# A change to a kernel

A Trainium2 kernel in raw Bass. Each change is traced through the code before it is run; then its result is given, and at the end why.

## The inputs

From the reference program:

~~~python
D_MODEL = 1024
BATCH = 1
SEQ = 512
DEPTH = 2
N_MEM = 256
N_MIXERS = 2
N_A = (DEPTH + 1) // 2
N_B = DEPTH // 2
MIX_WIDTH = D_MODEL
MEM_HEADS = 4
MEM_HEAD_DIM = MIX_WIDTH // 4 // MEM_HEADS
MEM_WIDTH = MEM_HEADS * MEM_HEAD_DIM
MIXER_WIDTH = MIX_WIDTH - MEM_WIDTH
GLA_HEADS = 4
GLA_DV = MIXER_WIDTH // GLA_HEADS
GLA_DK = GLA_DV // 2
GLA_HK = GLA_HEADS * GLA_DK
GLA_GATE_RANK = 16
GLA_GATE_TAU = 16.0
GLA_CHUNK = 64
GLA_IN = 2 * GLA_HK + MIXER_WIDTH + GLA_GATE_RANK + MEM_WIDTH + MIX_WIDTH
DIL_GROUPS = ((128, 1), (512, 4), (2048, 16))
DIL_HEADS = 6
DIL_HEAD_DIM = MIXER_WIDTH // DIL_HEADS
DIL_IN = len(DIL_GROUPS) * 3 * MIXER_WIDTH + MEM_WIDTH + MIX_WIDTH
ROPE_THETA = 500000.0
ROPE_DIM = DIL_HEAD_DIM // 4
NORM_EPS = 1e-6
GRID_W = 64
CTX_LEN = 256
MIX_WIDTH_2 = D_MODEL
NA_HEADS = 6
NA_HEAD_DIM = 64
NA_WIDTH = NA_HEADS * NA_HEAD_DIM
NA_WIN_H = 8
NA_WIN_W = 16
NA_QBLOCK = 16
NA_STRIP = NA_QBLOCK + NA_WIN_W
DIFF_HEADS = 4
DIFF_QK_DIM = 48
def setup_inputs(seed=0):
    out = dict(first_inputs(seed))
    for name, value in second_inputs(seed + 1).items():
        if name != "x":
            out[name + "_2"] = value
    return out
def setup_inputs(seed=0):
    import zlib
    import numpy as np
    out = dict(_drawn_inputs(seed))
    spreads = {}
    factors = {'mem_norm_w': 8.0,
     'norm_w': 2.84,
     'b_gate': 2.716,
     'gla_norm_w': 5.555,
     'na_rpb_2': 8.0,
     'diff_lk2_2': 8.0,
     'conv_b_2': 6.689,
     'conv_ln_b_2': 8.0}
    for name, (base, spread) in spreads.items():
        noise = np.random.default_rng([zlib.crc32(name.encode()), seed]).standard_normal(out[name].shape)
        drawn = base * np.exp(spread * noise) if base else spread * noise
        out[name] = __import__('jax').numpy.asarray(drawn.astype(out[name].dtype))
    for name, factor in factors.items():
        out[name] = (out[name] * factor).astype(out[name].dtype)
    return out
~~~

## The kernel

This version passes the check below. Parts that the changes do not touch are left out, as marked.

~~~python
from contextlib import ExitStack
import itertools
import math
import numpy as np
import concourse.bass as bass
from concourse import mybir
ALU = mybir.AluOpType
ACT = mybir.ActivationFunctionType
F32 = mybir.dt.float32
I32 = mybir.dt.int32
F32R = mybir.dt.float32r
AX_X = mybir.AxisListType.X
AX_XY = mybir.AxisListType.XY
P = 128
D = 1024
KT = D // P
T = 512
TT = T // P
NMEM = 256
CT = NMEM // P
EPS = 1e-6
BANK = 512
BANKS = 8
WCOLS = 512
WSLOTS = 3
WNARROW = 384
MODC = 384
MODS = 3 * D // MODC
GROUP = 32
GROUPS = P // GROUP
UNITS = 4
B_UNITS = 6
HT_BANKS = 5
DEPTH = 3
YO_SPLITS = {4: ((0, 0), (0, 1)), 5: ((0, 3),), 6: ((0, 2), (1, 0)), 7: ((1, 1), (1, 3)), 8: ((1, 2),)}
YO_ROWS = (((0, 3), (6, 8)), ((3, 6),))
MH, MD = 4, 64
GH, GK, GV = 4, 96, 192
GCHUNK = 64
GRANK = 16
GTAU = 16.0
BH, BD = 6, 128
BG = 3
DIL = 4
NH, ND = 6, 64
GRID_W, GRID_H = 64, 8
NQB = 4
STRIP = 32
DH, DD, DV = 4, 48, 96
DPAD = 64
CW = 256
CF = CW // P
TAPS = 31
HALO = TAPS // 2
ROW = T + NMEM + 3 * HALO
KEYS = T + NMEM
NEG = -1e30
C_NK, C_NV, C_DK, C_DV, C_NQ, C_NG, C_DQ, C_DG, C_CA, C_CB, C_CG = (
    0, 384, 768, 1152, 1536, 1920, 2304, 2688, 3072, 3328, 3584)
A_Q, A_K, A_V, A_G, A_M, A_GATE = 0, 384, 768, 1536, 1552, 1808
V_C, V_MEM, V_NORM, V_GPRE, V_GPOST, V_GLA, V_SUB, V_CB, V_LG, V_LB = 0, 16, 24, 40, 56, 72, 75, 81, 85, 89
V_BM = 93
V_EARLY = V_NORM
V_ROWS = V_BM + 2 * 3 * D // P
CW_ROWS = 2 * TAPS
STRIP_START = (0, 8, 24, 32)
BIAS_KIND = (0, 1, 1, 2)
BIAS_OFF = (0, -8, -16)
RPB = NH * 15 * 31
RPB_PAD = 16
# ... lines 71 to 107 left out
FINAL_NORMS = (("F", 0), ("F", 1), ("C0", 0), ("C0", 1), ("F", 2), ("C0", 2), ("F", 3), ("C0", 3))
def schedule():
    s = []
    add = lambda readers, *key: s.append((key, readers))
# ... lines 112 to 166 left out
    def modulation():
        n = next(chunk_no)
        if n:
            l, j = divmod(n - 1, MODS)
            add("v", "modC", l, j)
            if j == MODS - 1:
                add("", "modT", l)
        if n < 2 * MODS:
            add("v", "mod", *divmod(n, MODS))
# ... lines 176 to 254 left out
        def turn(slot):
            for n in (2 * slot - 2, 2 * slot - 1):
                if 0 <= n < len(turns):
                    add("a", "dX", l, *turns[n])
            for n in (2 * slot, 2 * slot + 1):
                if n < len(turns):
                    what, t = turns[n]
                    add("v" if t < TT else "a", "dP", l, what, t)
# ... lines 263 to 279 left out
        def beside(n):
            if n == 0:
                add(*values[1])
                turn(5)
                add("vv", "dv", l, 0)
            elif n == 1:
                half(2)
                add("vv", "dv", l, 1)
                turn(6)
            elif n == 3:
                add(*values[2])
# ... lines 291 to 296 left out
    for key, readers in s:
# ... lines 298 to 320 left out
def out_tiles(key):
    return {("wout", "A"): range(TT), ("wout", "B"): range(TT - 1), ("woutl", "B"): (TT - 1,)}[key]
def out_jobs(key):
    tiles = out_tiles(key)
    return [(t, n) for pair in (tiles[0:2], tiles[2:3], tiles[3:4]) for n in range(2) for t in pair]
def split_jobs(key):
    if key[0] in ("nkc", "nq", "nvF", "Bproj"):
        return 3
    return {"gate": 1, "dF": 1, "cv": 2, "qm": 2, "Aqk": 1}.get(key[0], 0)
def split_banks(key, n):
    if key[0] == "cv":
        return [(0, 0), (1, 0), (0, 1), (1, 1)][:n]
    groups = split_jobs(key)
    if key[0] == "gatec":
        return [(0, 1)]
    if key[0] == "nkc":
        return [(g, 1) for g in range(n)]
    if key[0] in ("nq", "nvF", "gate", "dF") and n == 2 * groups:
        return [(g, c) for g in range(groups) for c in range(2)]
    return [(g, 0) for g in range(groups)]
def neighbour_units():
    return [(n, j) for n in range(NQB) for j in range(NH // 2)]
def neighbourhood(add, l):
# ... lines 344 to 346 left out
    def filled():
        step = gates.pop(0)
        add(*step)
        return step[1:] == ("gate", f"C{l}", NH // 2 - 1)
    def silu(due):
        if due:
            add("", "gS", l, 0)
    def product(u):
        n, j = units[u]
        add("v" * (j == NH // 2 - 1), "nPV", l, n, j)
    def softmax(u):
        if u < len(units):
            add("", "nM", l, *units[u])
            add("", "nE", l, *units[u])
# ... lines 361 to 369 left out
    for u, unit in enumerate(units):
# ... lines 371 to 380 left out
        else:
            softmax(u + 2)
            if l and u:
                product(u - 1)
            due = filled()
        silu(due)
        add("", "taps", l, ("n", u), 2 - l)
        if u + DEPTH < len(units):
            add("aa", "nS", l, *units[u + DEPTH])
    product(len(units) - 1)
    assert not gates
def turn_banks(key):
    if key[0] == "cvZ":
        return range(BANKS - 1)
    if key[2] == "k" or key[3] >= TT:
        return range(BANKS - 1)
    slot = (6 + key[3] + CT * (key[1] == 0)) // 2 + (key[0] == "dX")
    return (range(BANKS - 1), (4, 5, 6), (4, 6))[max(slot, 4) - 4]
def diff_tiles(l):
    return ([TT + t for t in range(CT)] if l == 0 else []) + list(range(TT))
def diff_items(l):
    return [(t, h) for t in diff_tiles(l) for h in range(DH)]
# ... lines 403 to 405 left out
    def projected(u):
        todo.extend((u, half, piece) for half in range(2) for piece in range(2))
    def project():
        u, half, piece = todo.pop(0)
        add("v" if piece else "", "yo", l, u, half, piece)
# ... lines 411 to 450 left out
    before, last = tiles[-2:]
# ... lines 452 to 496 left out
def hybrid_stack_kernel(nc, ins, consts, out):
    steps = schedule()
    base, readers, order_of = {}, [], {}
    for n, (key, who) in enumerate(steps):
# ... lines 501 to 505 left out
    for key, _ in steps:
        emptied = {"nE": ("nS", *key[1:]), "oN": ("dPV", *key[1:], DH - 1)}.get(key[0], key)
        if key[0] not in ("nS", "dPV"):
# ... lines 509 to 512 left out
    for key, who in steps:
# ... lines 514 to 524 left out
    with ExitStack() as ctx:
        def sb(name, shape, dt=F32):
            return ctx.enter_context(nc.sbuf_tensor(name, shape, dt))
        def sem(name):
            return ctx.enter_context(nc.semaphore(name))
        def dram(name, shape):
            return nc.dram_tensor(name, shape, F32, kind="Internal").ap()
        arena_cols = 29696
        with (nc.sbuf_tensor("arena", [P, arena_cols], F32) as arena, nc.sbuf_tensor("hT", [P, KT, T], F32) as hT,
              nc.sbuf_tensor("wring", [P, WSLOTS, KT * WCOLS], F32) as wring,
              nc.sbuf_tensor("branch", [P, KT, T], F32) as branch):
# ... lines 536 to 540 left out
        def at(off, *dims, parts=P):
            n = math.prod(dims)
            v = arena[0:parts, off:off + n]
            if len(dims) == 1:
                return v
            names = "abcde"[:len(dims)]
            sizes = {c: d for c, d in zip(names[1:], dims[1:])}
            return v.rearrange(f"p ({' '.join(names)}) -> p {' '.join(names)}", **sizes)
        ident = sb("ident", [P, P])
        vec = sb("vec", [P, V_ROWS + 2 * CW_ROWS])
        modv = sb("modv", [P, 2, 2, KT, 2])
        dil_mask = sb("dil_mask", [P, 3 * P])
        na_mask = sb("na_mask", [P, 3, GRID_H * STRIP])
        diff_rope = sb("diff_rope", [P, 2, TT, DD])
        siluc = sb("siluc", [P, KT, GROUP])
        subw = sb("subw", [P, 2, 3])
        lam = sb("lam", [P, 2])
        stat = sb("stat", [P, 680])
        cols = [0]
        def stats(*dims):
            n = math.prod(dims)
            v = stat[:, cols[0]:cols[0] + n]
            cols[0] += n
            if len(dims) == 1:
                return v
            names = "abcde"[:len(dims)]
            sizes = {c: d for c, d in zip(names[1:], dims[1:])}
            return v.rearrange(f"p ({' '.join(names)}) -> p {' '.join(names)}", **sizes)
        minus_half = stats(4)
        gatev = stats(2, KT)
        modcol = stats(2, 3 * KT, 2)
        group_sum = stats(2)
        conv_w = vec[:, V_ROWS:].rearrange("p (f r) -> p f r", f=CF)
        hT_hi = hT_r[:, :, :]
        hT_lo = arena_r[:, 0:KT * T].rearrange("p (k t) -> p k t", k=KT)
        x = at(0, TT, D)
        memk = at(4096, 2, 2, NMEM)
        memv = at(5120, 2, CT, MH * MD)
        xn = at(6144, TT, D)
        mslots = [at(10240, KT, MODC), at(14336, KT, MODC)]
        modpart = at(29184, MODC)
        vrows = at(14336, P, parts=V_EARLY)
        vrows2 = at(27552, P, parts=V_ROWS - V_EARLY)
        crows = at(27680, CW, parts=CW_ROWS)
        memraw = at(14720, CT, D)
        memn = at(18816, CT, D)
        memT = at(16768, KT, NMEM)
        glow = at(18816, T, parts=GRANK)
        gv = at(19328, TT, GH * GV)
        glow_rows = at(18688, TT, GRANK)
# ... lines 591 to 651 left out
        def dprob(n, half, width):
            l, i = divmod(n, len(diff_items(0)))
            early = ({0: (3072, 3328), 1: (3584, 3840), 2: (0, 256), 3: (3072, 3328)},
                     {0: (0, 768), 1: (3072, 24576), 2: (12288, 26112), 3: (0, 768)})[l]
            if i in early:
                return at(early[i][half], width)
            if i % 3 == 2:
                return at(18688 + half * KEYS, width)
            off = i % 3 * 2 * KEYS + half * KEYS
            return hflat[:, off:off + width]
# ... lines 662 to 679 left out
        psum = ctx.enter_context(nc.psum_tensor("psum", [P, BANKS, BANK], F32))
        psum_full = sem("psum_full")
        evac = {"a": sem("evac_scalar"), "v": sem("evac_vector")}
        w_full = [sem(f"w_full{i}") for i in range(WSLOTS)]
        kv_first = sem("kv_first")
        vecs_in, vecs2_in, gla_in, const_in, mem_first, x_in = (sem(n) for n in (
            "vecs_in", "vecs2_in", "gla_in", "const_in", "mem_in0", "x_in"))
        mem_in = [mem_first, sem("mem_in1")]
        dve_chain, act_chain, pool_chain = sem("dve_chain"), sem("act_chain"), sem("pool_chain")
        silu_c, sq_done, rstd_ready, xn_ready = (sem(n) for n in ("silu_c", "sq_done", "rstd_ready", "xn_ready"))
        av_rounded, av_rest0, av_rest1 = sem("av_rounded"), sem("av_rest0"), sem("av_rest1")
        wide_hi, wide_lo, wide_lo_pool, out_hi, out_lo = (sem(n) for n in (
            "wide_hi", "wide_lo", "wide_lo_pool", "out_hi", "out_lo"))
        split_hi, split_lo, head_lo, hi_ready, x0_saved, x0_back, xc_back = (sem(n) for n in (
            "split_hi", "split_lo", "head_lo", "hi_ready", "x0_saved", "x0_back", "xc_back"))
        mod_late = sem("mod_late")
        yo_w_hi, yo_w_lo, yo_x_hi, yo_x_lo = (sem(n) for n in ("yo_w_hi", "yo_w_lo", "yo_x_hi", "yo_x_lo"))
        last_hi, last_lo = sem("last_hi"), sem("last_lo")
        mod_in, gate_row, gate_saved, silu_zero, sums_ready = (sem(n) for n in (
            "mod_in", "gate_row", "gate_saved", "silu_zero", "sums_ready"))
        gla_abs, gla_soft, gla_cum, gla_exps, gla_qin, gla_keys, gla_sq, gla_rstd, gla_zero = (sem(n) for n in (
            "gla_abs", "gla_soft", "gla_cum", "gla_exps", "gla_qin", "gla_keys", "gla_sq", "gla_rstd", "gla_zero"))
        mem_negmax, mem_probs, mem_gated = sem("mem_negmax"), sem("mem_probs"), sem("mem_gated")
        rope_in, rope_done, dil_negmax, dil_probs, st_saved, st_in, dil_diff, dil_exp, dil_weighted, dil_out = (
            sem(n) for n in ("rope_in", "rope_done", "dil_negmax", "dil_probs", "st_saved", "st_in", "dil_diff",
                             "dil_exp", "dil_weighted", "dil_out"))
        fw_in, xc_in, x_final, x_saved, x_back, pads_zero, lam_in, lam_dots, lam_exps, lam_ready = (sem(n) for n in (
            "fw_in", "xc_in", "x_final", "x_saved", "x_back", "pads_zero", "lam_in", "lam_dots", "lam_exps",
            "lam_ready"))
        rpb_saved, ebias_saved, bias_ready = (sem(n) for n in ("rpb_saved", "ebias_saved", "bias_ready"))
        bias_in = [sem(f"bias_in{j}") for j in range(NH // 2)]
        nv_saved, strips_in, na_negmax, na_probs, ctx_negmax, ctx_probs = (sem(n) for n in (
            "nv_saved", "strips_in", "na_negmax", "na_probs", "ctx_negmax", "ctx_probs"))
        sub_scaled, gates_ready = sem("sub_scaled"), sem("gates_ready")
        diff_staged, diff_negmax, diff_w, o_sq, o_rstd = (sem(n) for n in (
            "diff_staged", "diff_negmax", "diff_w", "o_sq", "o_rstd"))
        conv_done, ln_var, ln_rstd, ln_done = (sem(n) for n in ("conv_done", "ln_var", "ln_rstd", "ln_done"))
        gmul_in, y_sq, y_rstd, x_new, out_saved = (sem(n) for n in ("gmul_in", "y_sq", "y_rstd", "x_new", "out_saved"))
        def bank(key, i):
            return psum[:, held[base[key] + i][0]]
        def claim(pe, key, i):
            for n in earlier[base[key] + i]:
                pe.wait_ge(evac[readers[n]], ordinal[n])
            return bank(key, i)
        def full(eng, key, i):
            eng.wait_ge(psum_full, base[key] + i + 1)
            return bank(key, i)
        def read_by_pe(eng, key):
            eng.wait_ge(psum_full, base[key] + njobs[key])
        def evacuated(eng, key, i=-1):
            n = base[key] + i % njobs[key]
            eng.wait_ge(evac[readers[n]], ordinal[n])
        def cols_of(w, c0, n):
            return w.rearrange("(k p) c -> p k c", p=P)[:, :, c0:c0 + n]
# ... lines 734 to 771 left out
        def chunk(pe, name):
            n = chunk_at[name]
            pe.wait_ge(w_full[n % WSLOTS], loaded(n))
            return slot(n)
        def loads(n):
            return 3 if chunks[n][0][0] == "Bproj" else 1
        def slot(n):
            c = chunks[n][2]
            return wring[:, n % WSLOTS, 0:KT * c].rearrange("p (k c) -> p k c", c=c)
        def loaded(n):
            return 16 * sum(loads(m) for m in range(n % WSLOTS, n + 1, WSLOTS))
        def slot4(n):
            return wring[:, n % WSLOTS, 0:KT * 384].rearrange("p (k s c) -> p k s c", s=3, c=BD)
        def gate_chunk(ph, i):
            if ph == "A":
                return ("gate", ph, i // 3), (i % 3) * P
            if ph == "B":
                n = (i >= 3) + (i >= 5)
                return ("gate", ph, n), (i - (0, 3, 5)[n]) * P
            return (f"g{i // 3}", int(ph[1])), (i % 3) * P
# ... lines 792 to 814 left out
        def head_split(n):
            return n >= split_at[("gate", "A", 0), 0]
        def lo_count(n):
            return sum(head_split(m) == head_split(n) for m in range(n + 1))
        def split_room(n):
            u = split_place(n) - WSLOTS
            if n < split_bounds[0]:
                return (28672, 10240, 11264)[u]
            if n < before_mem:
                return (26112, 17408, 18432)[u]
            if n < split_bounds[1]:
                return (4096, 5120, 13312)[u]
            if n < split_bounds[2]:
                return (24576, 6144, 7168)[u]
            return 6144 + KT * P * u
# ... lines 830 to 834 left out
        def av_parts(i):
            at_ = chunk_at["Av", min(i, 1)]
            c, k = chunks[at_][2], ((0, KT), (0, KT - 1), (KT - 1, KT))[i]
            rest = wring_r[:, at_ % WSLOTS, 0:KT * c].rearrange("p (k c) -> p k c", c=c)
            return at_, slot(at_)[:, k[0]:k[1]], av_hi[i], rest[:, k[0]:k[1]]
        def av_pair(half, k):
            i = 0 if half == 0 else 1 + k // (KT - 1)
            j = k - (KT - 1) * (i == 2)
            _, _, hi, rest = av_parts(i)
            return hi[:, j], rest[:, j]
# ... lines 845 to 848 left out
        def wide_parts(name, l, n, q):
            at_ = chunk_at[name, l, n]
            room = wide_room[name, l][4 * n + q]
            part = lambda ring: ring[:, at_ % WSLOTS, 2 * q * WCOLS:(2 * q + 2) * WCOLS]
            return at_, part(wring), arena_r[:, room:room + 2 * WCOLS], part(wring_r)
        def wide_hi_count(name, l, n, q):
            return wide_list.index((name, l, n, q)) + 1
        def out_count(name, l, st, k):
            return out_list.index((name, l, st, k)) + 1
# ... lines 858 to 864 left out
        def last_use(n):
            key, g = split_list[n]
            if key[0] == "nkc":
                return base["nk", key[1]] + njobs["nk", key[1]]
            if key[0] == "gate" and key[1] == "C0":
                return base["gatec", "C0", key[2]] + 1
            last = max(i for i, (group, _) in enumerate(split_banks(key, njobs[key])) if group == g)
            return base[key] + last + 1
# ... lines 873 to 921 left out
        def hi_at(key, k):
            return KT * hi_keys.index(key) + k + 1
# ... lines 924 to 957 left out
        def stage_at(key):
            return stages.index(key)
        def stage_key(n):
            return ("dX", *stages[n][1:])
        def roped_at(key):
            return roped.index(key)
        all_diff = [(l, t, h) for l in range(2) for t, h in diff_items(l)]
        def diff_at(l, t, h):
            return all_diff.index((l, t, h))
        def diff_step(kind, n):
            return (kind, *all_diff[n])
        def diff_tile(l, t):
            return l * (TT + CT) + diff_tiles(l).index(t)
        def o_order(l, t):
            return diff_tile(l, t) + 1
        def halves(t, half):
            if t < TT:
                return psum[:, 2 * half:2 * half + 2, 0:KEYS // 2]
            return psum[:, 2 * half, 0:NMEM]
        def yo_at(l, t):
            return t - TT if t >= TT else CT + t if l == 0 else TT + CT + t
        def yo_rows(t, piece):
            rows = (0, 1, 2, 6, 7, 3, 4, 5)
            cut = 5 if t == TT - 1 else 4
            return rows[cut:] if piece else rows[:cut]
        def ln_pair(l, i):
            return 3 * l + i
        def bprob_tile(g, n):
            if g == 0:
                return bprob[:, P:2 * P] if n == 0 else bprob[:, 2 * n * P:(2 * n + 2) * P]
            return bprob[:, (4 + 4 * g + n) * P:(5 + 4 * g + n) * P]
        def dil_tile(g, n):
            if g == 0:
                return 3 + n // 2, (n % 2) * 2 * P, P if n == 0 else 0
            return 4 + g, n * P, P * g
        def gates_silu(l, part, st):
            return 3 * l + 1 + part + st
        def strips_free(eng, l, n, j):
            if neighbour_units().index((n, j)) < len(nprobT[l]):
                eng.wait_ge(nv_saved, 16 * (l + 1))
        def unit_no(l, n, j):
            return l * len(neighbour_units()) + neighbour_units().index((n, j))
        def bias_no(l, n, j):
            return (l * 3 + BIAS_KIND[n]) * (NH // 2) + j + 1
        def self_bias(pool, l, kind, j):
            if (l, kind) == (0, 0):
                pool.wait_ge(const_in, 48)
            pool.wait_ge(bias_in[j], 16 * GRID_H * (3 * l + kind + 1))
            v = bias[:, j]
            nc.gpsimd.tensor_tensor(v, v, na_mask[:, kind].unsqueeze(1).to_broadcast([P, 2, GRID_H * STRIP]),
                                    ALU.add).then_inc(bias_ready, 1)
        PT_BANKS = ((0, 4), (4, 3), (7, 4), (11, 4))
        PT_TILES = (1, 2, 3, 4, 5, 6, 7, 8, 9, 10, 11, 12, 13, 14, 15)
        DS_BANK = {0: (0, 0), 1: (1, 0), 2: (0, 1), 3: (1, 1), 4: (3, 0), 5: (2, 0), 6: (3, 1)}
        DS_LAST = (2, 3, 5, 6)
        VECS_IN = 16 * 4
        VECS2_IN = 16 * 24
        X_SAVED = (16, 16 * (1 + TT))
        def mod_key(n):
            return ("mod", *divmod(n, MODS))
# ... lines 1018 to 1054 left out
        def _(sp):
            def late_vectors():
                n_vec = 0
                def piece(r, c, src):
                    sp.dma_start(vrows2[r - V_EARLY:r - V_EARLY + src.shape[0], c:c + src.shape[1]], src).then_inc(vecs2_in, 16)
                    return 1
# ... lines 1061 to 1091 left out
            for _, what, arg in sync_items():
# ... lines 1093 to 1177 left out
                elif what == "gmul":
                    l = arg
                    if l == 0:
                        read_by_pe(sp, ("dF", 0, "v", 2))
                        sp.dma_start(xc, ins["ctx_2"][0].rearrange("(t p) d -> p t d", p=P)).then_inc(xc_back, 16)
                    sp.wait_ge(gate_saved, 32 * (l + 1))
                    sp.wait_ge(ln_done, CF * (2 + l))
                    for c in range(2):
# ... lines 1186 to 1191 left out
        def _(pool):
            count = {"chain": 0}
            def chained(ins):
                count["chain"] += 1
                ins.then_inc(pool_chain, 1)
                pool.wait_ge(pool_chain, count["chain"])
            def root(rs, ss, n, done):
                chained(nc.gpsimd.tensor_scalar(rs, ss, 1.0 / n, EPS, ALU.mult, ALU.add))
                width = rs.shape[1]
                nc.gpsimd.tensor_tensor(rs, rs, minus_half[:, 0:width], ALU.pow).then_inc(done, 1)
            def norm_roots(ph, t):
                _, _, _, ss, rs = norms[ph]
                pool.wait_ge(sq_done, norm_no[ph, t])
                root(rs[:, t:t + 1], ss[:, t:t + 1], D, rstd_ready)
            nc.gpsimd.memset(siluc[:, :, :], 0.0).then_inc(silu_zero, 1)
            chained(nc.gpsimd.memset(minus_half, -0.5))
            zeros = lam_junk[0:1, 0:2 * RPB_PAD]
# ... lines 1209 to 1221 left out
            for key, _ in steps:
                kind = key[0]
                if kind == "modT":
                    l = key[1]
                    pool.wait_ge(gate_row, l + 1)
                    for c in range(2):
                        pool.dma_start(gate_dram[l, c].rearrange("(k p) -> p k", p=P), gatev[:, c],
                                       allow_slow_non_contiguous=True).then_inc(gate_saved, 16)
                elif kind == "Aproj":
                    h = key[1]
# ... lines 1232 to 1319 left out
        def _(act):
            count = {"chain": 0}
            def chained(ins):
                count["chain"] += 1
                ins.then_inc(act_chain, 1)
                act.wait_ge(act_chain, count["chain"])
            def free(ins):
                ins.then_inc(evac["a"], 1)
            def move(out, in_, scale=1.0):
                return nc.scalar.activation(out, in_, ACT.Copy, scale=scale)
            def square(ph, t):
                src, dst, _, ss, _ = norms[ph]
                if ph == "c1":
                    dst = cxn1
                nc.scalar.activation(dst[:, t], src[:, t], ACT.Square, accum_out=ss[:, t:t + 1]).then_inc(sq_done, 1)
            def final_squares(key, turns):
                for ph, t in turns:
                    if ph == "F":
                        evacuated(act, key, out_jobs(key).index((t, 1)))
                    else:
                        act.wait_ge(x_final, t + 1)
                    square(ph, t)
            def rows(r, src, n):
                act.dma_start(vrows[r:r + n, :], src).then_inc(vecs_in, 16)
            act.dma_start(ident[:, :], consts["ident"]).then_inc(vecs_in, 16)
            rows(V_MEM, ins["mem_norm_w"].rearrange("(r c) -> r c", c=P), KT)
            rows(V_C, ins["c_2"][0].rearrange("(r c) -> r c", c=P), KT)
# ... lines 1347 to 1350 left out
            for key, _ in steps:
                kind = key[0]
                if kind == "vecT" and key[1] == 0:
# ... lines 1354 to 1356 left out
                    evacuated(act, key)
                    act.wait_ge(silu_zero, 1)
                    nc.scalar.activation(siluc[:, :, 0:2].rearrange("p k c -> p c k"),
                                         vec[:, V_C:V_C + 2 * KT].rearrange("p (c k) -> p c k", c=2),
# ... lines 1361 to 1424 left out
                elif kind == "hT" and key[1] in "AB":
                    for k in range(KT):
                        c = V_NORM + KT * (key[1] == "B") + k
                        move(hT_hi[:, k], full(act, key, k)[:, :], vec[:, c:c + 1]).then_inc(hi_ready, 1)
                elif kind in ("hT", "hcT"):
                    l, c, dst, n = (int(key[1][1]), 0, hT_hi, T) if kind == "hT" else (key[1], 1, hcT_hi, NMEM)
# ... lines 1431 to 1517 left out
                elif kind == "wout":
# ... lines 1519 to 1523 left out
                    else:
                        act.wait_ge(xc_in, 16)
                        act.wait_ge(gate_saved, 64)
                        read_by_pe(act, ("BPV", BH - 1))
                        for t in range(CT):
# ... lines 1529 to 1678 left out
                elif kind == "cvZ":
                    l = key[1]
                    for i in range(njobs[key]):
                        st, f = divmod(i, CF)
                        n, c = (T, NMEM)[st], 2 * l + f
                        free(nc.scalar.activation(csilu[st][:, f], full(act, key, i)[:, 0:n], ACT.Silu,
                                                  bias=vec[:, V_LB + c:V_LB + c + 1], scale=vec[:, V_LG + c:V_LG + c + 1]))
                elif kind == "yo" and key[4]:
                    l, t, half = key[1:4]
# ... lines 1688 to 1698 left out
                if key in mod_after:
                    n = mod_after[key]
                    read_by_pe(act, key)
                    if n == 0:
                        read_by_pe(act, ("gate", "A", 7))
                    act.dma_start(mslots[n == mod_last - 1], cols_of(ins["w_mod_2"][n // MODS], n % MODS * MODC, MODC)).then_inc(
                        mod_late if n == mod_last - 1 else mod_in, 16)
        @block.vector
        def _(dve):
            count = {"chain": 0}
            taps = [0, 0]
            def chained(ins_):
                count["chain"] += 1
                ins_.then_inc(dve_chain, 1)
                dve.wait_ge(dve_chain, count["chain"])
            def free(ins_):
                return ins_.then_inc(evac["v"], 1)
            def mul(out, a, b):
                return nc.vector.tensor_tensor(out, a, b, ALU.mult)
            def scaled(out, a, s):
                return nc.vector.tensor_scalar(out, a, s, None, ALU.mult)
            def norm_scale(ph, t):
                src, dst, _, _, rs = norms[ph]
                dve.wait_ge(rstd_ready, norm_no[ph, t])
                scaled(dst[:, t], src[:, t], rs[:, t:t + 1]).then_inc(xn_ready, 1)
            def final_rows(t):
                dve.wait_ge(rstd_ready, norm_no["F", t])
                nc.vector.scalar_tensor_tensor(x[:, t], x[:, t], norms["F"][4][:, t:t + 1], fw,
                                               ALU.mult, ALU.mult).then_inc(x_final, 1)
            def conv_taps(l, n):
                total = CF * TAPS
                width = T if l else T + HALO + NMEM
                for done in range(taps[l], min(taps[l] + n, total)):
# ... lines 1732 to 1736 left out
                    if tap == 0:
                        c = V_CB + 2 * l + f
                        ins_ = nc.vector.tensor_scalar(dst, src, w, vec[:, c:c + 1], ALU.mult, ALU.add)
                    else:
                        ins_ = nc.vector.scalar_tensor_tensor(dst, src, w, dst, ALU.mult, ALU.add)
                    taps[l] += 1
                    if taps[l] == total:
                        ins_.then_inc(conv_done, 1)
                    else:
                        chained(ins_)
            def diff_combine(n):
                l, t, h = all_diff[n]
                evacuated(dve, ("dS", l, t, h))
                rec, s, w = d_rec[:, diff_tile(l, t) % 2, :, h], d_s[:, n % 4], d_w[:, n % 4]
                chained(nc.vector.reciprocal(rec, s))
                chained(nc.vector.scalar_tensor_tensor(w, s[:, 0:1], lam[:, l:l + 1], rec[:, 1:2], ALU.mult, ALU.mult))
                width = KEYS if t < TT else NMEM
                p1, p2 = dprob(n, 0, width), dprob(n, 1, width)
                nc.vector.scalar_tensor_tensor(p1, p2, w, p1, ALU.mult, ALU.add).then_inc(diff_w, 1)
            for key, _ in steps:
                kind = key[0]
                if kind == "vecT" and key[1] == 0:
                    for t in range(CT):
                        norm_scale("m", t)
                    free(nc.vector.tensor_copy(vec[:, 0:V_EARLY], full(dve, key, 0)[:, 0:V_EARLY]))
                    evacuated(dve, key)
                    nc.vector.tensor_reduce(group_sum, ident[:, :].rearrange("p (g c) -> p c g", c=GROUP)[:, 0:2], AX_X,
                                            ALU.add).then_inc(sums_ready, 1)
                elif kind == "vecT":
                    free(nc.vector.tensor_copy(vec[:, V_EARLY:], full(dve, key, 0)[:, 0:V_ROWS - V_EARLY + 2 * CW_ROWS]))
                    evacuated(dve, key)
                    for l in range(2):
                        chained(scaled(subw[:, l], vec[:, V_SUB + 3 * l:V_SUB + 3 * l + 3], 1.0 - lam_init[l]))
                    dve.wait_ge(lam_in, 64)
                    dve.wait_ge(rpb_saved, 96)
                    for l in range(2):
                        for q in range(2):
                            ins_ = nc.vector.tensor_tensor_reduce(
                                out=lam_junk, in0=lam_v[:, l, 2 * q], in1=lam_v[:, l, 2 * q + 1], scale=1.0,
                                scalar=0.0, op0=ALU.mult, op1=ALU.add, accum_out=lam_st[:, l, q:q + 1])
                            if (l, q) != (1, 1):
                                chained(ins_)
                    ins_.then_inc(lam_dots, 1)
                    dve.wait_ge(lam_exps, 1)
                    for l in range(2):
                        chained(nc.vector.tensor_tensor(lam[:, l:l + 1], lam_st[:, l, 1:2], lam_st[:, l, 0:1], ALU.subtract))
                        chained(nc.vector.tensor_scalar(lam[:, l:l + 1], lam[:, l:l + 1], lam_init[l], None, ALU.subtract))
                elif kind == "mod":
                    free(nc.vector.tensor_copy(modpart, full(dve, key, 0)[:, 0:MODC]))
                elif kind == "modC":
                    l, j = key[1:]
                    n = MODC // P
                    r = V_BM + l * 3 * KT + j * n
                    free(nc.vector.tensor_tensor(modcol[:, l, j * n:(j + 1) * n],
                                                 full(dve, key, 0)[:, 0:2 * n].rearrange("p (n c) -> p n c", c=2),
                                                 vec[:, r:r + n].unsqueeze(2).to_broadcast([P, n, 2]), ALU.add))
                elif kind == "memkv" and key[1] == 0:
                    for t in range(TT):
                        norm_scale("A", t)
                elif kind == "modT":
                    l = key[1]
                    b = modcol[:, l].rearrange("p (s k) c -> p s k c", s=3)
                    evacuated(dve, ("modC", l, MODS - 1))
                    per_feature = lambda r: vec[:, r + l * KT:r + (l + 1) * KT].unsqueeze(2).to_broadcast([P, KT, 2])
                    nc.vector.scalar_tensor_tensor(modv[:, l, 0], b[:, 1], 1.0, per_feature(V_GPRE), ALU.add, ALU.mult)
                    if l == 1:
                        dve.wait_ge(gate_saved, 32)
                    nc.vector.tensor_copy(modv[:, l, 1], b[:, 0])
                    mul(gatev.rearrange("p c k -> p k c"), b[:, 2], per_feature(V_GPOST)).then_inc(gate_row, 1)
                elif kind == "memT":
                    for i in (1, 3):
                        b = full(dve, key, i)
                        c = V_MEM + 2 * i
                        scaled(memT[:, 2 * i], b[:, 0:NMEM], vec[:, c:c + 1])
                        free(scaled(memT[:, 2 * i + 1], b[:, NMEM:], vec[:, c + 1:c + 2]))
                elif kind == "split" and head_split(key[1]):
                    _, w, hi, rest = split_weights(key[1])
# ... lines 1814 to 1848 left out
                elif kind == "hT" and key[1] in "AB":
                    if key[1] == "B":
                        dve.wait_ge(x0_saved, 16 * TT)
                    for k in range(KT):
                        c = V_NORM + KT * (key[1] == "B") + k
                        dve.wait_ge(hi_ready, hi_at(key, k))
                        free(nc.vector.scalar_tensor_tensor(hT_lo[:, k], bank(key, k)[:, :], vec[:, c:c + 1],
                                                            hT_hi[:, k].bitcast(F32), ALU.mult, ALU.subtract))
                elif kind in ("hT", "hcT"):
# ... lines 1858 to 1888 left out
                elif kind == "Aproj":
# ... lines 1890 to 1902 left out
                    by_chunk = lambda v: v.rearrange("p (n c) -> p n c", c=GCHUNK)
                    last = by_chunk(t3)[:, :, GCHUNK - 1:GCHUNK].to_broadcast([GK, T // GCHUNK, GCHUNK])
                    nc.vector.tensor_tensor(by_chunk(t4), last, by_chunk(t3), ALU.subtract).then_inc(gla_cum, 1)
                    dve.wait_ge(gla_exps, 3 * h + 3)
# ... lines 1907 to 1909 left out
                elif kind == "AA":
# ... lines 1911 to 1913 left out
                    if h >= 2:
                        read_by_pe(dve, ("Ao", h - 2))
                    free(nc.vector.copy_predicated(gA[:, h % 2], gmask.unsqueeze(1).to_broadcast([P, TT, P]),
                                                   full(dve, key, 0)[:, :].rearrange("p (t q) -> p t q", q=P)))
                elif kind == "AdS":
# ... lines 1919 to 1936 left out
                elif kind == "mS":
                    ph = "AB".index(key[1])
                    def mem_normalise(i):
                        evacuated(dve, key, i)
                        chained(nc.vector.reciprocal(m_rec[:, ph, i], m_sum[:, ph, i]))
                        mul(mprob[:, i], mprob[:, i],
                            m_rec[:, ph, i].unsqueeze(2).to_broadcast([P, 2, NMEM])).then_inc(mem_probs, 1)
                    for i in range(8):
                        b = full(dve, key, i)
                        chained(nc.vector.reduce_max(m_max[:, ph, i], b[:, :].rearrange("p (h m) -> p h m", h=2), AX_X))
                        scaled(m_neg[:, ph, i], m_max[:, ph, i], -mem_scale).then_inc(mem_negmax, 1)
                        if i:
# ... lines 1949 to 1961 left out
                elif kind == "AoT":
                    for f in range(6):
                        evacuated(dve, ("gate", "A", f))
                        free(nc.vector.scalar_tensor_tensor(branch[:, f], full(dve, key, f)[:, :],
                                                            vec[:, V_GLA + f % 3:V_GLA + f % 3 + 1], branch[:, f],
                                                            ALU.mult, ALU.mult))
                elif kind == "xf":
# ... lines 1969 to 2041 left out
                elif kind == "Bw":
# ... lines 2043 to 2060 left out
                    v = bprob[:, 8 * P:].rearrange("p (g n k) -> p g n k", g=2, n=TT)
                    mul(v, v, b_w[:, 1:3, 1].unsqueeze(3).to_broadcast([P, 2, TT, P])).then_inc(dil_weighted, 1)
                elif kind == "BT":
                    h = key[1]
# ... lines 2065 to 2190 left out
                elif kind == "cW":
# ... lines 2192 to 2194 left out
                    v = cprob[:, h % 2]
                    mul(v, v, c_rec[:, h % 2].unsqueeze(2).to_broadcast([P, CT, NMEM])).then_inc(ctx_probs, 1)
                elif kind == "cPV":
                    l, h = key[1:]
# ... lines 2199 to 2202 left out
                elif kind == "dS":
# ... lines 2204 to 2208 left out
                    for i in range(2):
                        full(dve, key, i)
                        chained(nc.vector.reduce_max(d_max[:, p, i:i + 1], halves(t, i), AX_XY if t < TT else AX_X))
                        scaled(d_neg[:, p, i:i + 1], d_max[:, p, i:i + 1], -diff_scale).then_inc(diff_negmax, 1)
                elif kind == "dPV":
# ... lines 2214 to 2217 left out
                elif kind == "oN":
# ... lines 2219 to 2223 left out
                    free(mul(by_head(otok[:, m % 2]), by_head(full(dve, ("dPV", l, t, DH - 1), 0)[:, 0:DH * DV]),
                             o_rs[:, t].unsqueeze(2).to_broadcast([P, DH, DV])))
                elif kind == "doT":
                    l, t = key[1:]
                    dst = branch if t < TT else cbranch
                    dve.wait_ge(sub_scaled, 3 * (l + 1))
                    v = dst[:, 3:6, (t % TT) * P:(t % TT + 1) * P]
                    turned = full(dve, key, 0)[:, 0:3 * P].rearrange("p (f q) -> p f q", f=3)
                    if (l, t) == (1, TT - 1):
                        hi, lo = row_hi[t % 2][:, 3:6], branch_r[:, 3:6, t * P:(t + 1) * P]
                        read_by_pe(dve, ("yo", 1, t - 2, 1, 1))
                        mul(hi, turned, v).then_inc(last_hi, 1)
                        free(mul(v, turned, v))
                        evacuated(dve, key, 0)
                        nc.vector.scalar_tensor_tensor(lo, v, 1.0, hi.bitcast(F32), ALU.mult, ALU.subtract).then_inc(last_lo, 1)
                    else:
                        free(mul(v, turned, v))
                elif kind == "cvT":
                    l = key[1]
# ... lines 2243 to 2289 left out
        def _(pe):
            def done(ins_):
                ins_.then_inc(psum_full, 1)
            def product(out, pairs):
                pairs = list(pairs)
                for i, (lhsT, rhs) in enumerate(pairs):
                    ins_ = nc.tensor.matmul(out, lhsT, rhs, start=i == 0, stop=i == len(pairs) - 1)
                return ins_
            def features(out, w, c0, m, rhs):
                return product(out, ((w[:, k, c0:c0 + m], rhs[:, k]) for k in range(KT)))
            def turn_tokens(pe, key, src, k):
                b = claim(pe, key, k)
                for t in range(TT):
                    ins_ = turn(b[:, t * P:(t + 1) * P], src[:, t, k * P:(k + 1) * P])
                done(ins_)
# ... lines 2305 to 2343 left out
            def tokens(out, lhs, t, w, c0, n):
                return product(out, ((lhs[:, k, t * P:(t + 1) * P], w[:, k, c0:c0 + n]) for k in range(KT)))
            def turn(out, in_):
                n = in_.shape[0]
                return nc.tensor.transpose(out, in_, ident[0:n, 0:n])
            def norm_in(ph):
                pe.wait_ge(xn_ready, norm_pe[ph])
            def early_rows(key):
                pe.wait_ge(xn_ready, norm_pe[key[1]] - 1)
                src = norms[key[1]][1]
                for k in range(HT_BANKS):
                    b = claim(pe, key, k)
                    for t in range(TT - 1):
                        turn(b[:, t * P:(t + 1) * P], src[:, t, k * P:(k + 1) * P])
            for key, _ in steps:
# ... lines 2359 to 2369 left out
                    done(ins_)
                elif kind == "mod":
                    l, j = key[1:]
                    pe.wait_ge(silu_c, 1)
                    n = l * MODS + j
                    if n == mod_last - 1:
                        pe.wait_ge(mod_late, 16)
                    else:
                        pe.wait_ge(mod_in, 16 * (n + 1 - (n == mod_last)))
                    w = mslots[n == mod_last - 1]
                    b = claim(pe, key, 0)
                    for k in range(KT):
                        g = GROUP * (k % GROUPS)
                        ins_ = nc.tensor.matmul(b[g:g + GROUP, 0:MODC], siluc[:, k], w[:, k], start=k < GROUPS,
                                                stop=k >= KT - GROUPS)
                    done(ins_)
                elif kind == "modC":
                    evacuated(pe, ("mod", *key[1:]))
                    pe.wait_ge(sums_ready, 1)
                    b = claim(pe, key, 0)
                    for i in range(MODC // P):
                        ins_ = product(b[:, 2 * i:2 * i + 2], [(modpart[:, i * P:(i + 1) * P], group_sum)])
                    done(ins_)
                elif kind == "nk":
                    l = key[1]
                    src = norms[f"C{l}"][1]
                    parts = [split_weights(split_at[("nkc", l), g])[2:] for g in range(3)]
                    banks = [claim(pe, key, g) for g in range(3)]
                    for k in range(KT):
                        evacuated(pe, ("hT", f"C{l}"), k)
                        for g, (hi, lo) in enumerate(parts):
                            for p, (w, v) in enumerate(((hi, hT_hi), (hi, hT_lo2), (lo, hT_hi))):
                                ins_ = nc.tensor.matmul(banks[g], w[:, k], v[:, k], start=k + p == 0, stop=(k, p) == (KT - 1, 2))
                            if k == KT - 1:
                                done(ins_)
                        if k + HT_BANKS < KT:
                            turn_tokens(pe, ("hT", f"C{l}"), src, k + HT_BANKS)
                elif kind == "dFp":
                    split_features(("dF", *key[1:]), 0, 0, 0, range(KT // 2))
                elif kind == "dF" and key[2] == "v":
# ... lines 2410 to 2498 left out
                elif kind == "Aproj":
                    h = key[1]
                    if h == 0:
                        pe.wait_ge(gla_in, 64)
                        evacuated(pe, ("Aglow",))
                    done(product(claim(pe, key, 0)[0:GK, :], [(wgu[:, h * GK:(h + 1) * GK], glow)]))
                elif kind == "AA":
                    h = key[1]
# ... lines 2507 to 2509 left out
                    for t in range(TT):
                        cut = slice(t * P, (t + 1) * P)
                        ins_ = product(b[:, cut], [(gkin[:, h % 2, cut], gq[:, h, cut])])
                    done(ins_)
                    b = claim(pe, key, 1)
# ... lines 2515 to 2517 left out
                elif kind == "AdS":
# ... lines 2519 to 2523 left out
                    for i in range(4):
                        b = claim(pe, key, i)
                        for n in range(T // GCHUNK - 1):
# ... lines 2527 to 2529 left out
                            lo = half * GCHUNK
                            ins_ = product(b[0:GK, DS_BANK[n][1] * GV:(DS_BANK[n][1] + 1) * GV],
                                           [(gkot[lo:lo + GCHUNK, h % 2, t], gv[lo:lo + GCHUNK, t, h * GV:(h + 1) * GV])])
                        done(ins_)
# ... lines 2534 to 2548 left out
                elif kind == "mS":
# ... lines 2550 to 2553 left out
                    for i in range(8):
# ... lines 2555 to 2557 left out
                        for j in range(2):
                            ins_ = product(b[:, j * NMEM:(j + 1) * NMEM], [(qmem[ph][lo:lo + MD, j, t * P:(t + 1) * P],
                                                                            memk[lo:lo + MD, l, j])])
                        done(ins_)
# ... lines 2562 to 2570 left out
                elif kind == "mPV":
# ... lines 2572 to 2575 left out
                    for j in range(2):
                        b = claim(pe, key, j)
                        for h in (2 * j, 2 * j + 1):
                            lo = (h % 2) * MD
                            ins_ = product(b[lo:lo + MD, :], ((memv[:, l, k, h * MD:(h + 1) * MD], mprobT[:, h, k])
                                                              for k in range(CT)))
                        done(ins_)
# ... lines 2583 to 2855 left out
_INS = ['x', 'mem', 'mem_norm_w', 'norm_w', 'w_memkv', 'w_out', 'w_in_a', 'w_gate_up', 'b_gate', 'gla_norm_w', 'w_in_b',
# ... lines 2857 to 2859 left out
def kernel(**inputs):
# ... lines 2861 to 2864 left out
    for name in _INS:
        a = np.ascontiguousarray(inputs[name])
        arrays[f"in_{name}"] = a
        ins[name] = nc.dram_tensor(f"in_{name}", a.shape, mybir.dt.from_np(a.dtype), kind="ExternalInput").ap()
    for name, a in constants().items():
        arrays[f"const_{name}"] = a
        consts[name] = nc.dram_tensor(f"const_{name}", a.shape, mybir.dt.from_np(a.dtype), kind="ExternalInput").ap()
    out = nc.dram_tensor("out", (1, T, D), F32, kind="ExternalOutput").ap()
# ... lines 2873 to 2876 left out
~~~

## The check

Each version is built for the chip and then run in the instruction-level simulator with its race detector on. The run must end, and the outputs must be finite and agree with the reference within bounds. A version can fail by a data race, a semaphore race, a deadlock, NaN or inf, wrong values, a read of memory that it has not written, or a refusal by the build. The simulator fills memory that was never written with NaN and refuses most reads of bytes that still belong to an earlier tile.

## Change 1, to the kernel above

~~~diff
--- before.py
+++ after.py
@@ -569,7 +569,7 @@
         minus_half = stats(4)
         gatev = stats(2, KT)
         modcol = stats(2, 3 * KT, 2)
-        group_sum = stats(2)
+        mod_sum = stats(MODC // P, 2)
         conv_w = vec[:, V_ROWS:].rearrange("p (f r) -> p f r", f=CF)
         hT_hi = hT_r[:, :, :]
         hT_lo = arena_r[:, 0:KT * T].rearrange("p (k t) -> p k t", k=KT)
@@ -695,8 +695,8 @@
         mod_late = sem("mod_late")
         yo_w_hi, yo_w_lo, yo_x_hi, yo_x_lo = (sem(n) for n in ("yo_w_hi", "yo_w_lo", "yo_x_hi", "yo_x_lo"))
         last_hi, last_lo = sem("last_hi"), sem("last_lo")
-        mod_in, gate_row, gate_saved, silu_zero, sums_ready = (sem(n) for n in (
-            "mod_in", "gate_row", "gate_saved", "silu_zero", "sums_ready"))
+        mod_in, gate_row, gate_saved, silu_zero = (sem(n) for n in (
+            "mod_in", "gate_row", "gate_saved", "silu_zero"))
         gla_abs, gla_soft, gla_cum, gla_exps, gla_qin, gla_keys, gla_sq, gla_rstd, gla_zero = (sem(n) for n in (
             "gla_abs", "gla_soft", "gla_cum", "gla_exps", "gla_qin", "gla_keys", "gla_sq", "gla_rstd", "gla_zero"))
         mem_negmax, mem_probs, mem_gated = sem("mem_negmax"), sem("mem_probs"), sem("mem_gated")
@@ -1760,8 +1760,6 @@
                         norm_scale("m", t)
                     free(nc.vector.tensor_copy(vec[:, 0:V_EARLY], full(dve, key, 0)[:, 0:V_EARLY]))
                     evacuated(dve, key)
-                    nc.vector.tensor_reduce(group_sum, ident[:, :].rearrange("p (g c) -> p c g", c=GROUP)[:, 0:2], AX_X,
-                                            ALU.add).then_inc(sums_ready, 1)
                 elif kind == "vecT":
                     free(nc.vector.tensor_copy(vec[:, V_EARLY:], full(dve, key, 0)[:, 0:V_ROWS - V_EARLY + 2 * CW_ROWS]))
                     evacuated(dve, key)
@@ -1787,9 +1785,11 @@
                     l, j = key[1:]
                     n = MODC // P
                     r = V_BM + l * 3 * KT + j * n
-                    free(nc.vector.tensor_tensor(modcol[:, l, j * n:(j + 1) * n],
-                                                 full(dve, key, 0)[:, 0:2 * n].rearrange("p (n c) -> p n c", c=2),
-                                                 vec[:, r:r + n].unsqueeze(2).to_broadcast([P, n, 2]), ALU.add))
+                    turned = full(dve, key, 0)[:, 0:MODC].rearrange("p (n g c) -> p n c g", n=n, g=GROUPS)
+                    free(nc.vector.tensor_reduce(mod_sum, turned[:, :, 0:2], AX_X, ALU.add))
+                    evacuated(dve, key)
+                    chained(nc.vector.tensor_tensor(modcol[:, l, j * n:(j + 1) * n], mod_sum,
+                                                    vec[:, r:r + n].unsqueeze(2).to_broadcast([P, n, 2]), ALU.add))
                 elif kind == "memkv" and key[1] == 0:
                     for t in range(TT):
                         norm_scale("A", t)
@@ -2385,10 +2385,9 @@
                     done(ins_)
                 elif kind == "modC":
                     evacuated(pe, ("mod", *key[1:]))
-                    pe.wait_ge(sums_ready, 1)
                     b = claim(pe, key, 0)
                     for i in range(MODC // P):
-                        ins_ = product(b[:, 2 * i:2 * i + 2], [(modpart[:, i * P:(i + 1) * P], group_sum)])
+                        ins_ = turn(b[:, i * P:(i + 1) * P], modpart[:, i * P:(i + 1) * P])
                     done(ins_)
                 elif kind == "nk":
                     l = key[1]
~~~

### Trace

1. The hunks in diff order.
 - Hunk 1: in the `stat` tile, `group_sum = stats(2)` becomes `mod_sum = stats(MODC // P, 2)`. That is 6 fp32 columns instead of 2, and every later `stats` slice moves by 4.
 - Hunk 2: the semaphore `sums_ready` is no longer created.
 - Hunk 3: VectorE's reduction of `ident` into `group_sum`, with its increment, is removed from `vecT` 0.
 - Hunk 4: VectorE's `modC` becomes a reduce out of PSUM into `mod_sum`, a wait on its own `evac["v"]`, and a chained add into `modcol`.
 - Hunk 5: TensorE's `modC` loses its `sums_ready` wait. Three matmuls of 2 columns become three transposes of 128 columns in the same claimed bank.

2. Hunk 1, shape and space. `stats(3, 2)` has n = 6, names "ab" and sizes {b: 2}, so the view is [128, 3, 2]. `stat` keeps its 680 columns, so SBUF does not grow. Does the running column count pass 680? Printed so far: `minus_half` 4, `gatev` 16, `modcol` 2·24·2 = 96 and now 6, which ends at 122 instead of 118. The further `stats` calls lie in lines 924 to 957, left out, so the total cannot be formed. Only 4 columns are added. Nothing printed shows an overflow, and this remains the one unseen sum.

3. Hunk 2 and 3, removed names. `group_sum` had one printed writer (the reduce) and one printed reader (the `product` in `modC`); both go. `sums_ready` had one printed increment and one printed wait; both go. What did the wait order for TensorE? It ordered the write of `group_sum`, which no longer exists, and incidentally put TensorE after VectorE's evacuation of `vecT` 0. The remaining `evacuated(pe, ("mod", *key[1:]))` waits for VectorE's copy into `modpart`. That copy is issued after `evacuated(dve, key)` of `vecT` 0 on the same queue, so the later wait covers the earlier point.

4. Is `ident` in SBUF when TensorE reads it in `modC`? It is loaded by `act.dma_start(ident[:, :], consts["ident"]).then_inc(vecs_in, 16)`. TensorE's `vecT` lines are among those left out, so its wait on `vecs_in` is not shown. There is also a printed chain. A `mod` job waits `pe.wait_ge(silu_c, 1)`, and `siluc[:, :, 0:2]` is made from `vec`, which VectorE copies from the `vecT` 0 bank. VectorE's removed reduce read `ident` with no wait but `full` on that bank, in a version that passed the race detector. So the completion of `vecT` 0 on TensorE already came after the load of `ident`, and `modC` is later in TensorE's stream. No printed line writes `ident` again.

5. TensorE transposes. For i = 0, 1, 2 the input is `modpart[:, 0:128]`, `[:, 128:256]`, `[:, 256:384]`, each [128, 128] fp32. `turn` takes n = 128 and `ident[0:128, 0:128]`. The outputs are columns 0:128, 128:256 and 256:384 of one bank, 1536 of 2048 bytes, inside the 512-fp32 limit. Can three groups in one bank harm each other? The Trainium skill's PSUM page says a starting matmul clears the bank's written bits and not its data, and that several transposes packed into one bank are fine since nothing accumulates. The 2-byte pairing rule there concerns 1- and 2-byte elements, not these fp32 ones.

6. Is the whole of `modpart` defined? In `mod`, k = 0..3 start partitions 0:32, 32:64, 64:96 and 96:128; k = 4..7 add onto the same four quadrants. All 128 partitions and columns 0:384 are written, since `siluc[:, k]` has 32 columns, zeroed by `memset` with 0:2 filled afterwards. VectorE copies `[:, 0:MODC]` in full. No NaN enters.

7. Is the rest of the claimed bank free? `claim` waits for the earlier holders' evacuations and returns the whole bank `psum[:, ...]`; the old code used 6 columns and the new 384. Bank assignment lines are left out (fixed_banks), but `held` names a bank per job, not columns. `done(ins_)` still comes once, on the last transpose. The Trainium skill states that TensorE's matmuls complete in program order, and a transpose is a matmul with its mode on, so `psum_full` covers all three.

8. The reduce's values. `full(dve, key, 0)[:, 0:384]` split as (n=3, g=4, c=32) and reordered to p n c g has steps 128, 1, 32. Element (m, n, c, g) is bank column 128n + 32g + c, which is `modpart[32g + c, 128n + m]`. For m=5, n=2, c=1, g=3 it is column 353, hence `modpart[97, 261]`: group 3's partial for condition 1. `turned[:, :, 0:2]` is [128, 3, 2, 4], and `AX_X` sums the four groups into [128, 3, 2]. The old matmul gave out[m, 2n + c] as the same sum over p = c, 32+c, 64+c, 96+c. The values match, up to rounding.

9. Operand legality. The reduce has one PSUM input, dims of 128 partitions and 3 free dims, which other VectorE operands here also have (`[P, 2, TT, P]` in `Bw`). Its output is fp32 SBUF. The argument order equals that of the removed `tensor_reduce`. The add takes `mod_sum` and `vec[:, r:r+3]` broadcast to [128, 3, 2], both SBUF from partition 0, into `modcol[:, l, 3j:3j+3]`, [128, 3, 2]. For l=1, j=7, r = 93 + 24 + 21 = 138, ending at 141, which equals V_ROWS = 93 + 48. In bounds.

10. Same-engine read after write. The reduce writes `mod_sum` and increments `evac["v"]`; `evacuated(dve, key)` then waits for that ordinal before the add reads it. One increment per job is preserved, so later ordinals do not shift. The add goes through `chained`, which waits for its completion; the next `modC`'s reduce therefore cannot overwrite `mod_sum` while it is read.

11. Does early release of the bank expose anything? `evac["v"]` now fires at the reduce, before `modcol` is written. The next holder may overwrite the bank, but the add reads only SBUF. Who relied on this increment for `modcol`? `modT` uses `evacuated(dve, ("modC", l, MODS - 1))` and reads `modcol` on VectorE, which has already waited on `dve_chain` for every add. Its results reach others through `gate_row`. The wait moved to the chain, and it is stronger.

12. `modpart` reuse. `modulation` for n queues `modC` of n−1, then `mod` n. VectorE's copy of `mod` n into `modpart` follows `full` on `modC` n−1, so the transposes have finished reading. For n = 0 there is no earlier reader; for n = 16 only `modC` of (1, 7) is added. Nor is there a cycle: TensorE needs `mod`'s copy, VectorE then needs the transposes, and the added waits on VectorE are met by its own issued instructions.

13. Weighing. No fault is found in values, order or legality. The riskiest new access is the add's read of `mod_sum` just after the reduce, closed by `evacuated(dve, key)`. The remaining doubt is the unseen column total of `stat` and any hidden use of the removed names. The forecast is that the version passes.

Verdict before the run: it passes the check (chance of passing: 90 in 100).

### Result

The version passed the check. It also gave the right result on a Trainium2 chip.

## Why change 1 passed

A near version failed with a data race:

~~~text
RaceCondition: Single-core race (core 0)
READ(vec) without proper synchronization with prior op WRITE(vec) which is DVE instruction #3, but this READ is only synchronized with DVE instructions through #2.
Prior Instruction I-3115 : DVE TensorCopy wait:S[psum_full]>=1 out=[dt.float32@vec_set:[[265, 128], [1, 24]]] in=[dt.float32@psum_set:[[4096, 128], [1, 24]]]  update:S[evac_vector]++1
[cut]
~~~

From that version to this one:

~~~diff
--- before.py
+++ after.py
@@ -1760,4 +1760,5 @@
                         norm_scale("m", t)
                     free(nc.vector.tensor_copy(vec[:, 0:V_EARLY], full(dve, key, 0)[:, 0:V_EARLY]))
+                    evacuated(dve, key)
                 elif kind == "vecT":
                     free(nc.vector.tensor_copy(vec[:, V_EARLY:], full(dve, key, 0)[:, 0:V_ROWS - V_EARLY + 2 * CW_ROWS]))
~~~

The change removes the `tensor_reduce` into `group_sum` but keeps the line before it, `evacuated(dve, key)`. That wait could easily have gone with the reduce it seemed to serve. The near version lacked it, and its message shows what it orders: the write is the `TensorCopy` of columns 0 to 23 of `vec` (I-3115, DVE instruction #3), and the read of `vec` is synchronized only through DVE #2. Only the wait was added.

The reader is cut from the message. It is likely VectorE's own `memT` scaling: `scaled(memT[:, 2 * i], b[:, 0:NMEM], vec[:, c:c + 1])`, with c = 18 among the copied columns for i = 1. Its `full` waits on `psum_full`, which TensorE increments and that copy does not. ScalarE has its own `evacuated(act, key)`.

The rule is on the Trainium skill's VectorE page, and the message and its repair fit it: order on one VectorE queue does not make a read after a write safe, and a semaphore does.

The new pair follows the same rule: `evacuated(dve, key)` stands between the reduce into `mod_sum` and the add. `chained` covers `modcol` and the next reuse of `mod_sum`, and the transposes fill 384 of the bank's 512 columns. The near version on a chip is not run.

The trace in hindsight. The forecast was right. Steps 5, 8, 10 and 11 carry it: bank layout, group sums, the wait before the add, and the chained `modcol`. Step 4 is false in "with no wait but `full` on that bank": the removed reduce also stood behind `evacuated(dve, key)` and, through `norm_scale("m", t)`, `rstd_ready` waits. Step 3 used the kept wait only for TensorE's order and missed that it also protects VectorE's later reads of `vec`, so step 13 named another access as the riskiest. Step 12 is false in "only `modC` of (1, 7) is added": for n = 16 the printed `modulation` also queues `modT` of layer 1, which does no harm, since it does not touch `modpart`. The `stat` total (step 2), the load of `ident` (step 4) and the bank assignment (step 7) rested on left-out lines. The pass settles them for this version, along with the fear of a hidden use of the removed names.

To carry over. When a VectorE instruction is removed, keep the wait in front of it until every later read or write of the data it covered has been checked, those by VectorE itself included.
